# A change to a kernel

A Trainium2 kernel in Tile. Each change is traced through the code before it is run; then its result is given, and at the end why.

## The inputs

From the reference program:

~~~python
D_MODEL = 1024
BATCH = 1
SEQ = 512
DEPTH = 2
N_MIXERS = 2
RMS_EPS = 1e-6
L2_EPS = 1e-6
GDN_HEADS = 8
GDN_DK = 128
GDN_DV = 128
GDN_CONV = 4
GDN_CHUNK = 64
GDN_QK_WIDTH = GDN_HEADS * GDN_DK
GDN_V_WIDTH = GDN_HEADS * GDN_DV
GDN_IN_WIDTH = 2 * GDN_QK_WIDTH + 2 * GDN_V_WIDTH + 2 * GDN_HEADS
DIL_GROUPS = ((128, 1), (512, 4), (2048, 16))
N_DIL_GROUPS = 3
DIL_HEADS_PER_GROUP = 8
DIL_HEAD_DIM = 64
DIL_TOTAL_HEADS = N_DIL_GROUPS * DIL_HEADS_PER_GROUP
DIL_IN_WIDTH = 3 * DIL_TOTAL_HEADS * DIL_HEAD_DIM
DIL_OUT_WIDTH = DIL_HEADS_PER_GROUP * DIL_HEAD_DIM
ALIBI_MAX_BIAS = 8.0
FFN_HIDDEN = -(-8 * D_MODEL // (3 * 256)) * 256
kernel_name = "hybrid_gdn_dilated_swa_swiglu"
_drawn_inputs = setup_inputs
def setup_inputs(seed: int = 0) -> dict:
    key = jax.random.key(seed)
    ks = jax.random.split(key, 16)
    f32 = jnp.float32
    n_a = (DEPTH + 1) // 2
    n_b = DEPTH // 2
    out_scale = (2.0 * DEPTH) ** -0.5
    def nrm(k, shape, scale):
        return jax.random.normal(k, shape, f32) * scale
    def gain(k, shape):
        return 1.0 + 0.02 * jax.random.normal(k, shape, f32)
    dt = jnp.exp(jax.random.uniform(ks[6], (n_a, GDN_HEADS), f32, np.log(1e-3), np.log(1e-1)))
    return {
        "x": nrm(ks[0], (BATCH, SEQ, D_MODEL), 1.0),
        "norm_mix": gain(ks[1], (DEPTH, D_MODEL)),
        "norm_ffn": gain(ks[2], (DEPTH, D_MODEL)),
        "gdn_w_in": nrm(ks[3], (n_a, D_MODEL, GDN_IN_WIDTH), D_MODEL ** -0.5),
        "gdn_conv_w": nrm(ks[4], (n_a, GDN_CONV, 2 * GDN_QK_WIDTH + GDN_V_WIDTH), GDN_CONV ** -0.5),
        "gdn_a_log": jnp.log(jax.random.uniform(ks[5], (n_a, GDN_HEADS), f32, 1.0, 16.0)),
        "gdn_dt_bias": dt + jnp.log(-jnp.expm1(-dt)),
        "gdn_norm_w": gain(ks[7], (n_a, GDN_DV)),
        "gdn_w_out": nrm(ks[8], (n_a, GDN_V_WIDTH, D_MODEL), GDN_V_WIDTH ** -0.5 * out_scale),
        "dil_w_in": nrm(ks[9], (n_b, D_MODEL, DIL_IN_WIDTH), D_MODEL ** -0.5),
        "dil_q_norm": gain(ks[10], (n_b, DIL_HEAD_DIM)),
        "dil_k_norm": gain(ks[11], (n_b, DIL_HEAD_DIM)),
        "dil_w_out": nrm(ks[12], (n_b, DIL_OUT_WIDTH, D_MODEL), DIL_OUT_WIDTH ** -0.5 * out_scale),
        "ffn_w_in": nrm(ks[13], (DEPTH, D_MODEL, 2 * FFN_HIDDEN), D_MODEL ** -0.5),
        "ffn_w_out": nrm(ks[14], (DEPTH, FFN_HIDDEN, D_MODEL), FFN_HIDDEN ** -0.5 * out_scale),
    }
def setup_inputs(seed=0):
    import zlib
    import numpy as np
    out = dict(_drawn_inputs(seed))
    spreads = {}
    factors = {'norm_mix': 4.937,
     'norm_ffn': 4.918,
     'gdn_norm_w': 8.0,
     'dil_q_norm': 8.0,
     'dil_k_norm': 8.0}
    for name, (base, spread) in spreads.items():
        noise = np.random.default_rng([zlib.crc32(name.encode()), seed]).standard_normal(out[name].shape)
        drawn = base * np.exp(spread * noise) if base else spread * noise
        out[name] = __import__('jax').numpy.asarray(drawn.astype(out[name].dtype))
    for name, factor in factors.items():
        out[name] = (out[name] * factor).astype(out[name].dtype)
    return out
~~~

## The kernel

This version passes the check below. Parts that the changes do not touch are left out, as marked.

~~~python
import heapq
import itertools
import math
from contextlib import ExitStack
import numpy as np
import concourse.bass as bass
import concourse.tile as tile
from concourse import mybir
F32 = mybir.dt.float32
F32R = mybir.dt.float32r
I32 = mybir.dt.int32
AF = mybir.ActivationFunctionType
# ... lines 13 to 15 left out
T = 512
D = 1024
KD = D // 128
NCH = T // 128
# ... lines 20 to 25 left out
PAGES = 59
APAGES = 30
SCORES = 16
VALUES = 3
AHEAD = True
# ... lines 31 to 37 stand in the diff
LANES = ((0, 4), (1, 5), (2, 6), (3, 7))
LATENCY = 0.0
ALATENCY = 0.1
PRODUCT = 0.196
KEEP = 0.6
# ... lines 43 to 58 left out
BANKS = {'mm': 2, 'sm': 3, 'ch': 3}
ABANKS = {'mm': 3, 'sm': 2, 'ch': 3}
class Clocked:
    def __init__(self, weave, engine, fixed, per, pointer, near, behind):
        self.weave, self.engine, self.busy = weave, engine, 0.0
        self.fixed, self.per, self.pointer, self.near, self.behind = fixed, per, pointer, near, behind
    def __getattr__(self, op):
        f = getattr(self.engine, op)
        def call(out, *args, **kw):
# ... lines 68 to 70 left out
            self.busy = (max(self.busy, self.weave.now + (PRODUCT if product else 0.0)) + self.fixed
                         + self.pointer * sum(size(v) == 1 for v in reads) + self.per * max(map(size, [out] + reads))
                         + (0.0 if product else self.near))
            return f(out, *args, **kw)
        return call
    def ready(self):
        return max(self.busy + self.behind - self.weave.now, 0.0)
    def next(self):
        return max(self.busy - self.weave.now - KEEP, 0.0)
class Banks:
    def __init__(self, weave, n):
        self.weave, self.free, self.total, self.waiting = weave, n, n, []
    def release(self, after):
        def later():
            yield after
            if self.waiting:
                self.weave.spawn(self.waiting.pop(0))
            else:
                self.free += 1
        self.weave.spawn(later())
class Weave:
    def __init__(self):
        self.now, self.n, self.heap, self.when, self.waiting, self.latency = 0.0, 0, [], {}, {}, LATENCY
# ... lines 94 to 96 left out
    def spawn(self, gen, delay=0.0):
        self.push(self.now + delay, gen)
    def fire(self, key, delay=0.0):
        delay = delay if isinstance(delay, float) else delay.ready() + self.latency
        self.when[key] = self.now + delay
        for gen in self.waiting.pop(key, ()):
            self.push(self.when[key], gen)
    def step(self):
        t, _, gen = heapq.heappop(self.heap)
        self.now = max(self.now, t)
        for y in gen:
            if isinstance(y, float):
                self.push(self.now + y, gen)
            elif isinstance(y, Clocked):
                self.push(self.now + y.ready() + self.latency, gen)
            elif isinstance(y, Banks):
                if y.free:
                    y.free -= 1
                    self.push(self.now, gen)
                else:
                    y.waiting.append(gen)
            elif y in self.when:
                self.push(max(self.now, self.when[y]), gen)
# ... lines 120 to 122 left out
    def run(self, gen):
        for y in gen:
            if isinstance(y, Banks):
                while not y.free:
                    self.step()
                y.free -= 1
            elif y is not None:
                while y not in self.when or self.now < self.when[y]:
                    if y in self.when and (not self.heap or self.heap[0][0] > self.when[y]):
                        self.now = self.when[y]
                        break
                    self.step()
            while self.heap and self.heap[0][0] <= self.now:
                self.step()
# ... lines 137 to 140 left out
class Trunk:
# ... lines 142 to 145 left out
        self.pages = pool("pages", bufs=1)
        self.wp = pool("w", bufs=2)
        self.small = pool("small", bufs=2)
        self.ps = pool("ps", bufs=1, space=PSUM)
        self.dram = pool("dram", bufs=1, space=DRAM)
        nc = tc.nc
        W = self.weave = Weave()
        self.xs, self.hurry = {}, False
        self.kinds = {n: Banks(W, k) for n, k in BANKS.items()}
        self.sm, self.ch, self.main = (self.kinds[n] for n in ("sm", "ch", "mm"))
        self.V = Clocked(W, nc.vector, 0.069, 1.04e-3, 0.061, 0.0, 0.13)
        self.S = Clocked(W, nc.scalar, 0.051, 0.833e-3, 0.093, 0.042, 0.144)
        self.G = Clocked(W, nc.gpsimd, 0.1, 2.2e-3, 0.0, 0.0, 0.075)
    def page(self, dtype=F32):
        return self.pages.tile([128, T], dtype, name="page", bufs=PAGES)
    def bank(self):
        return self.ps.tile([128, T], F32, name="bank", bufs=8)
# ... lines 163 to 166 left out
        have = {n: b.total for n, b in self.kinds.items()}
# ... lines 168 to 174 left out
        V = self.V
# ... lines 176 to 189 left out
        self.S.activation(h, x, AF.Copy, scale=w)
        yield self.S
        self.V.scalar_tensor_tensor(l, x, w, h.bitcast(F32), op0=OP.mult, op1=OP.subtract)
        return h, l
    def fresh(self, n, f, w):
        W, V, S, G = self.weave, self.V, self.S, self.G
# ... lines 196 to 217 left out
    def rms_steps(self, n):
        W, V, S, sm = self.weave, self.V, self.S, self.sm
# ... lines 220 to 230 left out
        rb = self.page()
        S.activation(rb, ss, AF.Copy)
        sm.release(S)
        self.r, self.rb = r, rb
        W.fire(("rb", n), S)
    def together(self, posts, n):
        ps = []
        for _ in posts:
            yield self.main
            ps.append(self.bank())
        w = [next(self.ws) for _ in posts]
        events = [("x", n, k) for k in range(KD)]
        xs = [lambda k=k: self.xs[n, k] for k in range(KD)]
        for k0, k1 in (0, KD - 1), (KD - 1, KD):
            for wi, p in zip(w, ps):
                yield from self.gemm_steps(p, wi, xs, events, k0, k1)
        for p, post in zip(ps, posts):
            self.weave.spawn(post(p))
    def start(self):
        nc, a = self.nc, self.a
        V, S, G, P = nc.vector, nc.scalar, nc.gpsimd, nc.tensor
# ... lines 252 to 259 left out
        for j in ORDER:
            if j == "W":
                next(self.ws)
                arrival += 2 * TILE
                self.weave.fire(("weights", n), arrival)
# ... lines 265 to 268 left out
            else:
                arrival += TILE
                for name in ("in", len(self.x)), ("ready", "raw", len(self.x)):
                    self.weave.fire(name, arrival)
                self.load_x(len(self.x))
        self.ident, self.upper, self.far = (self.cc[:, i * 128:(i + 1) * 128] for i in range(3))
        zero = self.page(F32R)
# ... lines 276 to 278 left out
        one = self.small.tile([128, 1], F32, name="one")
        S.activation(one, self.ones[:, :1], AF.Tanh)
        ps = self.bank()
# ... lines 282 to 290 left out
        W, w = self.weave, self.nmix
        k3 = lambda t: t.rearrange("p (k n) -> p k n", k=KD)
        halves = self.page(F32R)[:, :KD * 4 * H]
        wh, wl = (k3(halves)[:, :, i * 16:(i + 1) * 16] for i in range(2))
        S.activation(wh, k3(wab), AF.Copy)
        V.tensor_sub(wl, k3(wab), wh.bitcast(F32))
        def gates():
            yield self.sm
            self.pab = self.bank()
            for k in range(KD):
                yield "x", "raw", k
                for i, x in enumerate(self.xs["raw", k]):
                    P.matmul(self.pab[:32], lhsT=halves[:, k * 32:(k + 1) * 32], rhs=x, start=k + i == 0,
                             stop=k == KD - 1 and i == 1)
                    W.now += 0.2134
            W.fire(("gates",))
        sums = {}
        def squares(k):
            yield "in", k
            sq = self.page()
# ... lines 311 to 322 left out
            W.fire(("added", k), 0.0)
        def total():
# ... lines 325 to 330 left out
            yield from self.rms_steps(0)
        def highs(n):
            for k in range(KD):
                yield "ready", n, k
                if n == "raw":
                    yield max(RAW + PACE * k - W.now, 0.0)
                yield from self.room(self.S)
                h = self.page(F32R)
                self.S.activation(h, self.x[k], AF.Copy, scale=w[:, k:k + 1])
                self.xs[n, k] = h, self.page(F32R)
                W.fire(("high", n, k), self.S)
        def lows(n):
            for k in range(KD):
                yield "high", n, k
                yield from self.room(self.V)
                h, l = self.xs[n, k]
                self.V.scalar_tensor_tensor(l, self.x[k], w[:, k:k + 1], h.bitcast(F32), op0=OP.mult, op1=OP.subtract)
                W.fire(("x", n, k), self.V)
        def normalised(E, ks):
            yield "rb", 0
            for k in ks:
                yield from self.room(E)
                E.tensor_mul(self.x[k], self.x[k], self.rb)
                W.fire(("ready", 0, k), E)
        W.spawn(gates())
        for n in "raw", 0:
            W.spawn(highs(n))
            W.spawn(lows(n))
        for k in range(KD):
            W.spawn(squares(k), LATE)
        W.spawn(total())
# ... lines 362 to 370 stand in the diff
        n, m = math.prod(rhs.shape[1:]), lhsT.shape[-1]
        self.weave.now += max(2 * n, n + m) * 0.833e-3
    def turn(self, out, in_, ident=None):
        self.nc.tensor.transpose(out, in_, self.ident if ident is None else ident)
        self.weave.now += 0.107
    def gemm_steps(self, ps, w, xs, events=(), k0=0, k1=KD, base=0):
        wh, wl, block = w
        for k in range(k0, k1):
# ... lines 379 to 384 left out
            for i, (lhsT, rhs) in enumerate(((wh, xh), (wh, xl), (wl, xh))):
                self.nc.tensor.matmul(ps, lhsT=lhsT[:, c], rhs=rhs, start=k + i == 0,
                                      stop=k == len(xs) - 1 and i == 2)
                self.weave.now += 0.2134
                if i == 2 and (k - base + 1) * 128 == wh.shape[1]:
                    self.weave.fire(("used", block))
                yield None
    def stream(self, blocks):
        nc, W = self.nc, self.weave
        raws, halves = {}, {}
        def load(i):
            if i < len(blocks):
                src, n = blocks[i]
                raws[i] = self.wp.tile([128, n * 128], F32, name="wraw", bufs=3)
                nc.sync.dma_start(raws[i], src)
        def split(i):
# ... lines 401 to 403 left out
            raw, n = raws.pop(i), blocks[i][1]
# ... lines 405 to 407 left out
            for c in (slice(0, n * 64), slice(n * 64, n * 128)):
                self.S.activation(h[:, c], raw[:, c], AF.Copy)
                yield self.S
                E = self.G if i in POOL else self.V
                yield from self.room(E)
# ... lines 413 to 418 left out
        for i in range(len(blocks)):
# ... lines 420 to 423 left out
            if i + 1 < len(blocks):
                nxt = split(i + 1)
                W.spawn(nxt, 0.3)
            load(i + 3)
            yield *halves.pop(i), i
    def gdn(self):
        nc, tc, a = self.nc, self.tc, self.a
        mat, turn = self.mat, self.turn
        W, V, S, G, sm, chain, main = self.weave, self.V, self.S, self.G, self.sm, self.ch, self.main
        N = NCH * H
        with tc.tile_pool(name="gk", bufs=1) as gk, tc.tile_pool(name="gw", bufs=2) as gw:
# ... lines 435 to 437 left out
            ch = lambda c: slice(c * 128, (c + 1) * 128)
            c3 = lambda t: t.rearrange("p (c h) -> p c h", c=NCH)
            cb = lambda t: t[:, None, :].to_broadcast([128, NCH, H])
# ... lines 441 to 446 left out
            def decays():
                for _ in range(4):
                    yield pages
                t = self.page()
# ... lines 451 to 457 left out
                ps = self.bank()
                turn(ps[:, :128], t[:, :128])
                m4 = lambda t: t.rearrange("p (c j) -> p c j", c=NCH)
                chunk = self.cc[:, 392:396, None].to_broadcast([128, NCH, 128])
                rhs = self.page(F32R)
                V.tensor_copy(m4(rhs)[:64], chunk[:64])
                V.tensor_mul(m4(rhs)[64:], ps[64:, None, :128].to_broadcast([64, NCH, 128]), chunk[64:])
# ... lines 465 to 468 left out
                lhsT = [self.page(F32R) for _ in range(2)]
# ... lines 470 to 474 left out
                W.fire(("span",), G)
# ... lines 476 to 722 left out
            def head(h):
# ... lines 724 to 770 left out
                for c in range(NCH):
# ... lines 772 to 802 left out
                    if state is None:
                        V.tensor_copy(ot[:, ch(c)], pc[:, 384:])
                    else:
                        tmp = gw.tile([128, 128], F32, name="otmp", bufs=4)
                        S.activation(tmp, pc[:, :128], AF.Copy, scale=egc[:, i:i + 1])
                        W.spawn(total(ot[:, ch(c)], tmp, pc[:, 384:], ("total", h, c)))
                    if state is None:
                        chain.release(V)
                    if c < NCH - 1:
                        state = new
                        yield max(ready - W.now, 0.0) + W.latency
# ... lines 814 to 816 left out
                W.spawn(sumsq(ot, own(h, 0), ("o", h)), 0.6)
            def total(out, a, b, key):
# ... lines 819 to 821 left out
                W.fire(key, V)
            def lane(hs):
                yield "solve", hs[0] // 4
                yield STAGGER * (hs[0] % 2)
                for h in hs:
                    yield from head(h)
            def o_scale(hs):
# ... lines 829 to 836 left out
                ro = gw.tile([128, 4 * NCH], F32, name="ro", bufs=4)[:, :len(hs) * NCH]
                yield V
                yield from self.rsqrt(ro, so, gw)
                yield V
                for n, h in enumerate(hs):
                    for c in range(NCH):
                        i = n * NCH + c
                        S.activation(kt[h][:, ch(c)], kt[h][:, ch(c)], AF.Copy, scale=ro[:, i:i + 1])
                    yield S
                    yield sm
                    po = self.bank()
                    for c in range(NCH):
                        turn(po[:, ch(c)], kt[h][:, ch(c)])
                    S.activation(e2[h], po, AF.Copy, scale=hnw)
                    sm.release(S)
                    pages.release(S)
                    W.fire(("t", h), S)
            def gate_job(h):
                yield pages
                yield pages
                yield main
                w = next(self.ws)
                ps = self.bank()
                yield from self.gemm_steps(ps, w, tiles, events)
                def post():
                    z, th = self.page(), self.page()
                    S.activation(th, ps, AF.Tanh, scale=0.5)
                    yield S
                    V.scalar_tensor_tensor(z, th, 1.0, ps, op0=OP.add, op1=OP.mult)
                    main.release(V)
# ... lines 867 to 873 left out
                    oh, ol = self.page(F32R), self.page(F32R)
                    S.activation(oh, z, AF.Copy)
# ... lines 876 to 880 left out
                    W.fire(("os", h), V)
                W.spawn(post())
            def key_job(h):
                for _ in range(3):
                    yield pages
                kT[h], kt[h], e1[h] = (self.page() for _ in range(3))
                yield from conv_job(H + h, kT[h], kt[h], keys(h))
            def value_job(h):
                yield pages
                yield pages
                vbs[h] = self.page()
                yield from conv_job(2 * H + h, vbs[h], self.page(), values(h))
            def query_job(h):
                yield pages
                yield pages
                qTs[h] = self.page()
                yield from conv_job(h, qTs[h], self.page(), queries(h))
            def project_job(fs):
                ps = []
                for f in fs:
                    yield main
                    ps.append(self.bank())
                ws_ = [next(self.ws) for _ in fs]
                xs = [lambda k=k: os_[k] for k in range(KD)]
                events = [("os", k) for k in range(KD)]
# ... lines 906 to 913 stand in the diff
            for h in (0, 4):
                sums[h] = [gw.tile([128, 4, NCH], F32, name=n) for n in ("so", "sqq", "sk")]
            pages = Banks(W, PAGES - 17)
            W.spawn(decay())
            W.spawn(solve())
            for h in (0, 4):
                W.spawn(group(h))
            for hs in SETS:
                W.spawn(o_scale(hs))
            for hs in LANES:
                W.spawn(lane(hs))
            make = {"k": key_job, "v": value_job, "q": query_job, "z": gate_job}
            for j in JOBS.split():
                W.run(make[j[0]](int(j[1])))
            for _ in range(2 * KD):
                pages.release(0.0)
# ... lines 930 to 936 stand in the diff
        nc, V = self.nc, self.V
        late = self.ctx.enter_context(self.tc.tile_pool(name="late", bufs=1))
        tile = lambda n, name, dtype=F32: late.tile([128, n], dtype, name=name)
        dc = tile(512 + 96 + 146 + 2 + 36, "dc")
        nc.sync.dma_start(dc, self.a["dconsts"])
# ... lines 942 to 947 left out
        self.dc = dist, slopes, bones, wqk, eps, dc[:, 756:788], dc[:, 788:792]
    def dilated(self):
        nc, tc, a = self.nc, self.tc, self.a
        mat, turn = self.mat, self.turn
        W, V, S, G, sm, chain, main = self.weave, self.V, self.S, self.G, self.sm, self.ch, self.main
# ... lines 953 to 981 stand in the diff
                V.reciprocal(rr[:, 2], rr[:, 0])
                W.fire(("orders",), V)
            pages, scores, spaces = Banks(W, APAGES), Banks(W, SCORES), Banks(W, VALUES)
            qT, kT, vs, qs, rq, sd, om, pt, os_, done, gm = ({} for _ in range(11))
            w2, free = {}, [ak.tile([128, 2 * NCH * 192], F32, name=f"v{i}") for i in range(VALUES)]
            parts = lambda v: v.rearrange("p (t c u n) -> p t c u n", t=2, c=NCH, u=3)
            for v in free:
                for t in range(2):
                    G.memset(parts(v)[:, t, :, 1], 1.0)
            def finished(key, n):
                done[key] = done.get(key, 0) + 1
                return done[key] == n
            def squares(x, out=lambda t: t):
                sq, sh, sl = self.page(), self.page(F32R), self.page(F32R)
                S.activation(out(sq), x, AF.Square)
                yield S
                S.activation(sh, sq, AF.Copy)
# ... lines 999 to 1002 left out
            def q_post(g, p, ps):
                q = self.page()
                S.activation(plain(q, g), mixed(ps, g), AF.Copy, scale=wqk)
                sq, sh, sl = yield from squares(mixed(ps, g), lambda t: plain(t, g))
                main.release(0.0)
                pages.release(0.0)
                qT[g, p] = q
                qs[g, p] = sh, sl
                W.fire(("q", g, p), G)
# ... lines 1012 to 1018 stand in the diff
                y = self.page()
                yield sm
                pn = self.bank()
                self.nc.tensor.matmul(pn, lhsT=bones[:, :128], rhs=sh, start=True, stop=False)
                self.nc.tensor.matmul(pn, lhsT=bones[:, :128], rhs=sl, start=False, stop=True)
                W.now += 0.427
# ... lines 1025 to 1027 left out
                S.activation(y, y, AF.Exp, scale=-0.5)
# ... lines 1029 to 1031 left out
                sm.release(V)
                yield V
                V.scalar_tensor_tensor(y, sq, -3.0, y, op0=OP.add, op1=OP.mult)
                yield V
                pages.release(0.0)
                V.tensor_mul(t, t, y)
# ... lines 1038 to 1046 stand in the diff
                    if b == 0:
                        yield main
                        ps[c] = self.bank()[:, :256]
                    for k in range(4):
                        if c == 0:
# ... lines 1052 to 1080 stand in the diff
                    post, n = {"q": (q_post, 4), "k": (k_post, 5)}[j[0]]
                    for _ in range(n):
                        yield pages
                    posts.append(lambda ps, f=post, g=int(j[1]), p=int(j[2]): f(g, p, ps))
                yield from self.together(posts, 2)
            def factors(p):
                yield ("orders",)
# ... lines 1088 to 1090 left out
                t = self.bank()
                for g in range(3):
                    for i, s in enumerate(qs[g, p]):
                        self.nc.tensor.matmul(t[:6], lhsT=bones[:, 128 + g * 6:134 + g * 6], rhs=s,
                                              start=g + i == 0, stop=g + i == 3)
                        W.now += 0.2134
                        pages.release(0.0)
                yield pages
                sums = self.page()[:6]
                S.activation(sums, t[:6], AF.Copy)
                yield S
                for c in range(NCH):
                    turn(t[:, c * 6:c * 6 + 6], sums[:, ch(c)], self.ident[:6, :6])
                pages.release(0.0)
                x = aw.tile([128, 3, NCH, 2], F32, name="fx", bufs=3)
                y = aw.tile([128, 3, NCH, 2], F32, name="fy", bufs=3)
# ... lines 1107 to 1112 left out
                yield from self.rsqrt(f(y), f(x), aw)
                yield V
                V.tensor_mul(x, x, y)
                rq[p] = aw.tile([128, 3, NCH, 2], F32, name="rq", bufs=4)
# ... lines 1117 to 1120 left out
                sd[p] = aw.tile([128, 3, NCH, 2], F32, name="sd", bufs=4)
                V.tensor_mul(sd[p], x, slopes(p))
                W.fire(("rq", p), V)
            def to_keys(t, n, key):
                yield chain
                ps = self.bank()
                for c in range(n):
                    turn(ps[:, ch(c)], t[:, ch(c)])
                if key[1] == 2:
                    S.activation(t[:, :n * 128], ps[:, :n * 128], AF.Copy)
# ... lines 1131 to 1136 left out
                pt[key] = t
            def exchange(p, h, i, own):
                t = aw.tile([128, 128], F32, name="placed", bufs=3)
                V.tensor_mul(t.rearrange("p (b n) -> p b n", b=4), place[:, None, :].to_broadcast([128, 4, 32]),
                             own[:, :, None].to_broadcast([128, 4, 32]))
                gm[p, h, i] = t
                W.fire(("max", p, h, i), V)
                yield "max", p, h, 1 - i
                yield sm
                ps = self.bank()
                mat(ps[:, :NCH], gm[p, h, 1 - i], block)
                om[p, h, i] = aw.tile([128, NCH], F32, name=f"om{i}", bufs=8)
# ... lines 1149 to 1151 left out
            def near(p, h):
# ... lines 1153 to 1156 left out
                mx = aw.tile([128, NCH], F32, name="mx0", bufs=8)
                for bs in ((0, 1), (2, 3)):
                    yield scores
                    yield sm
                    ps = self.bank()
                    t = aw.tile([128, T], F32, name="pp", bufs=SCORES)
                    o = 0
                    spans = []
                    for b in bs:
                        k0 = max(b - 1, 0)
                        n = (b + 1 - k0) * 128
                        mat(ps[:, o:o + n], qT[0, p][f, ch(b)], kT[0, p][f, k0 * 128:(b + 1) * 128])
# ... lines 1169 to 1178 left out
                if finished((p, "near"), 2):
# ... lines 1180 to 1183 left out
                W.spawn(near_rest(p, h, mx, ts)) if AHEAD else (yield from near_rest(p, h, mx, ts))
            def near_rest(p, h, mx, ts):
                yield from exchange(p, h, 0, mx)
                for i, (t, spans) in enumerate(ts):
                    for b, o, n in spans:
                        S.activation(t[:, o:o + n], t[:, o:o + n], AF.Exp, bias=om[p, h, 0][:, b:b + 1],
                                     scale=rq[p][:, 0, b, h:h + 1])
# ... lines 1191 to 1194 left out
            def far(p, h):
                f = slice(h * 64, (h + 1) * 64)
                yield "rq", p
                mx = aw.tile([128, 2, NCH], F32, name="mx12", bufs=8)
                ts = []
                for g in (1, 2):
# ... lines 1201 to 1203 left out
                    ps = self.bank()
                    t = aw.tile([128, T], F32, name="pp", bufs=SCORES)
                    for c in range(NCH):
                        mat(ps[:, ch(c)], qT[g, p][f, ch(c)], kT[g, p][f, ch(c)])
                    for c in range(NCH):
                        V.scalar_tensor_tensor(t[:, ch(c)], dist[g], sd[p][:, g, c, h:h + 1], ps[:, ch(c)],
# ... lines 1210 to 1212 left out
                    V.reduce_max(mx[:, g - 1], seg(t), axis=AX)
# ... lines 1214 to 1222 left out
                W.spawn(far_rest(p, h, mx[:, 0], ts)) if AHEAD else (yield from far_rest(p, h, mx[:, 0], ts))
            def far_rest(p, h, mx, ts):
                yield from exchange(p, h, 1, mx)
                for g, t in zip((1, 2), ts):
                    for c in range(NCH):
                        S.activation(t[:, ch(c)], t[:, ch(c)], AF.Exp, bias=om[p, h, 1][:, c:c + 1],
                                     scale=rq[p][:, g, c, h:h + 1])
                        yield S.next()
                    yield S
                    yield from to_keys(t, NCH, (p, g, h, 1))
                W.fire(("far", p, h), 0.0)
            def value(p, h):
                yield "near", p, h
# ... lines 1236 to 1239 left out
                po = self.bank()
                def value(g, c):
                    v, t = vs[g, p]
                    return v[:, (t * NCH + c) * 192 + h * 64:][:, :128]
                for c in range(NCH):
                    for g in (1, 2):
                        mat(po[:, ch(c)], value(g, c), pt[p, g, h, 1][:, ch(c)], c == 0 and g == 1, False)
                    yield 0.1
                pieces = [pt[p, i, h, 0][:, ch(c)] for i in range(2) for c in range(3 + i)]
                for t, (b, kb) in zip(pieces, ((0, 0), (1, 0), (1, 1), (2, 1), (2, 2), (3, 2), (3, 3))):
                    mat(seg(po)[:, :, b * 32:(b + 1) * 32], value(0, kb), t, False, b == kb == 3)
# ... lines 1251 to 1254 left out
                if finished((p, "value"), 2):
                    spaces_free(vs[1, p][0], 1)
                    spaces_free(vs[0, p][0], 2)
                n, d = slice(h * 64, h * 64 + 64), slice(64 - h * 64, 128 - h * 64)
                if finished((p, "first"), 1):
                    for _ in range(4):
                        yield pages
                    pt[p] = self.page(), self.page()
                    W.fire(("room", p), 0.0)
                yield "room", p
                y, o = pt[p]
                S.activation(y[n], po[d], AF.Ln)
                yield S
                S.activation(y[n], y[n], AF.Exp, scale=-1.0)
# ... lines 1269 to 1276 left out
                if finished((p, "out"), 2):
                    oh, ol = self.page(F32R), self.page(F32R)
                    S.activation(oh, o, AF.Copy)
# ... lines 1280 to 1284 left out
                    W.fire(("out", p), V)
            def spaces_free(v, n):
                if finished((id(v), tuple(k for k in vs if vs[k][0] is v)), n):
                    free.append(v)
                    spaces.release(0.0)
            def project_job(fs):
                ps = []
                for f in fs:
                    yield main
                    ps.append(self.bank())
                for f in fs:
                    if f % 2 == 0:
                        w2[f] = w2[f + 1] = next(self.ws)
                tiles = [lambda k=k: os_[k] for k in range(4)]
                events = [("out", k) for k in range(4)]
                for k0, k1 in (0, 3), (3, 4):
# ... lines 1301 to 1307 stand in the diff
                for p in range(4):
                    for s in steps.split():
                        yield from {"n": near, "f": far}[s[0]](p, int(s[1]))
            self.nc.scalar.preload_act_table_set("natural_log_exp_and_others")
            self.divide(ABANKS)
            W.latency = ALATENCY
            W.spawn(orders())
            for p in range(4):
                W.spawn(factors(p))
                for h in range(2):
                    W.spawn(value(p, h))
            for steps in DLANES:
# ... lines 1320 to 1326 stand in the diff
                if i == 0:
                    self.divide(FBANKS)
            W.latency = LATENCY
    def ffn(self, layer):
        nc, W, V, S, G, main = self.nc, self.weave, self.V, self.S, self.G, self.main
        n = 2 * layer + 1
        self.divide(FBANKS)
        with self.tc.tile_pool(name=f"f{layer}", bufs=1) as fp:
            gs, hs = {}, {}
            def gate(j, ps):
                yield "rb", n
                g = self.page()
                V.tensor_mul(g, ps, self.rb)
                main.release(V)
# ... lines 1341 to 1343 left out
                W.fire(("g", n, j), S)
            def up(j, ps):
                yield "rb", n
                u = self.page()
                V.tensor_mul(u, ps, self.rb)
                main.release(V)
                yield V
                yield "g", n, j
                G.tensor_mul(u, u, gs.pop(j))
                yield G
                hh = self.page(F32R)
                hl = fp.tile([128, T], F32R, name="hl", bufs=KF)
                S.activation(hh, u, AF.Copy)
# ... lines 1357 to 1359 left out
                W.fire(("h", n, j), V)
            def project_job(f):
                yield main
                ps = self.bank()
                events = [("h", n, k) for k in range(KF)]
                tiles = [lambda k=k: hs[k] for k in range(KF)]
                for k0, k1 in FOUT:
                    yield from self.gemm_steps(ps, next(self.ws), tiles, events, k0, k1, k0)
                V.tensor_add(self.x[f], self.x[f], ps)
                main.release(V)
                W.spawn(self.store(f) if layer else self.fresh(2, f, self.nmix[:, KD:]))
            for j in range(KF):
                posts = [lambda ps, j=j: gate(j, ps), lambda ps, j=j: up(j, ps)]
                for group in [posts] if j == 0 else [[i] for i in posts]:
                    W.run(self.together(group, n))
            for f in range(KD):
                W.run(project_job(f))
    def store(self, f):
        yield self.V
        self.nc.sync.dma_start(self.out[:, f * T:(f + 1) * T], self.x[f])
def weights(a):
    first = {"k": H, "v": 2 * H, "q": 0, "z": 3 * H}
    gdn = [a["w0"][first[j[0]] + int(j[1])] for j in JOBS.split()] + [a["w0o"][f] for f in range(KD)]
# ... lines 1383 to 1390 stand in the diff
                     + [(a[f"fout{n}"][f][:, k0 * 128:k1 * 128], k1 - k0) for f in range(KD) for k0, k1 in FOUT])
    return gdn + ffn(0) + dil + out + ffn(1)
def build(ctx, tc, a, out, upto=99):
    t = Trunk(ctx, tc, a, out)
    with tc.manual_schedule():
# ... lines 1396 to 1404 left out
        else:
            for f in range(KD):
                t.weave.spawn(t.store(f), 2.0)
        t.weave.finish()
def blocks(w):
    k, f = w.shape
    return np.ascontiguousarray(w.reshape(k // 128, 128, f // 128, 128).transpose(2, 1, 0, 3)).reshape(f // 128, 128, k)
def features(v):
    v = np.asarray(v)
    return np.ascontiguousarray(v.reshape(-1, 128).T)
def layout(i):
    i = {k: np.asarray(v) for k, v in i.items()}
# ... lines 1417 to 1422 stand in the diff
    convw = np.ascontiguousarray(i["gdn_conv_w"][0].reshape(4, 24, 128).transpose(2, 1, 0)).reshape(128, 96)
    rep = lambda v: np.broadcast_to(v, (128, H))
    a["params"] = np.concatenate([features(i["norm_mix"]), features(i["norm_ffn"]), convw, rep(i["gdn_a_log"][0]),
                                  rep(i["gdn_dt_bias"][0]), features(i["gdn_norm_w"])], axis=1)
    a["w0o"] = blocks(i["gdn_w_out"][0])
    wi = i["ffn_w_in"]
    a["fin"] = np.ascontiguousarray(
        np.stack([blocks(wi[n]).reshape(2, KF, 128, D).transpose(1, 0, 2, 3) for n in range(2)]))
    for n in range(2):
        a[f"fout{n}"] = blocks(i["ffn_w_out"][n])
    w = i["dil_w_in"][0]
# ... lines 1434 to 1442 stand in the diff
    ident = np.eye(128)
    upper = p[:, None] <= p[None, :]
    late = np.where(p[:, None] > p[None, :], 1e30, 0.0)
    heads = p[:, None] % H == np.arange(H)[None, :]
    chunks = p[:, None] // H % NCH == np.arange(NCH)[None, :]
# ... lines 1448 to 1454 stand in the diff
    d2 = np.where((d >= 0) & (d % 4 == 0), 4 * d, far)
    head = lambda pair: np.arange(3)[:, None, None] * 8 + 2 * pair + np.arange(2)[None, None, :]
    slopes = [np.broadcast_to(-(2.0 ** (-8.0 * (head(pair) + 1) / 24)), (3, NCH, 2)).reshape(-1) for pair in range(4)]
    slopes = np.broadcast_to(np.concatenate(slopes), (128, 96))
    same = (p[:, None] // 64 == p[None, :] // 64) / 64.0
    which = [np.where(np.arange(6) // 2 == g, p[:, None] // 64 == np.arange(6) % 2, 0) for g in range(3)]
    table = np.concatenate([d0, d1, d2, slopes, same] + which, axis=1).astype(np.float32)
    place = p[:, None] % 32 == np.arange(32)[None, :]
    block = p[:, None] // 32 == np.arange(4)[None, :]
    places = np.concatenate([place, block], axis=1).astype(np.float32)
    norms = [np.tile(i[n][0], 2)[:, None] for n in ("dil_q_norm", "dil_k_norm")]
    a["dconsts"] = np.concatenate([table] + norms + [places], axis=1)
    return a
def kernel(**inputs):
    import concourse.bacc as bacc
    from concourse.bass_utils import run_bass_kernel_spmd
    arrays = layout(inputs)
    nc = bacc.Bacc("TRN2", target_bir_lowering=False, num_devices=1)
    a = {k: nc.dram_tensor("in_" + k, v.shape, F32, kind="ExternalInput").ap() for k, v in arrays.items()}
    out = nc.dram_tensor("out_y", (128, KD * T), F32, kind="ExternalOutput").ap()
# ... lines 1475 to 1479 stand in the diff
~~~

## The check

Each version is built for the chip and then run in the instruction-level simulator with its race detector on. The run must end, and the outputs must be finite and agree with the reference within bounds. A version can fail by a data race, a semaphore race, a deadlock, NaN or inf, wrong values, a read of memory that it has not written, or a refusal by the build. The simulator fills memory that was never written with NaN and refuses most reads of bytes that still belong to an earlier tile. Tile gives a tile its slot at its first write; tiles of one tag take their slots in the order in which the code first writes them, while other ready work may be reordered; a deadlock over slots is found when the kernel is built.

## Change 1, to the kernel above

~~~diff
--- before.py
+++ after.py
@@ -31,7 +31,7 @@
 LAST = ((0, 1, 2), (3,), (4,), (5,), (6,), (7,))
 FBANKS = {'mm': 6, 'sm': 2, 'ch': 0}
 LBANKS = {'mm': 3, 'sm': 2, 'ch': 3}
-DJOBS = 'k12 q21 q00 k20 k22 k13 k11 q10 q02 q20 k21 u0 q11 k02 v0 k00 q01 q22 v1 k10 k01 q12 q13 q23 k03 q03 k23 u1 v2 v3'
+DJOBS = 'k12 q21 q00 k20 k22 k13 k11 q10 q02 q20 k21 u0 u1 q11 k02 v0 k00 q01 q22 v1 k10 k01 q12 q13 q23 k03 q03 k23 u2 u3 v2 v3'
 DLANES = ('n0', 'n1', 'f0 f1')
 JOBS = 'k2 k1 k0 k7 k3 k4 k5 q4 k6 z1 v5 v6 v1 v0 z6 q5 v2 q0 q3 q1 z0 v4 q6 q2 v3 q7 v7 z3 z2 z4 z5 z7'
 SETS = ((0,), (1,), (2,), (3,), (4,), (5,), (6,), (7,))
@@ -362,9 +362,9 @@
         on_pool = NORM
         W.spawn(normalised(self.G, on_pool))
         W.spawn(normalised(self.V, [k for k in range(KD) if k not in on_pool]))
-    def load_x(self, k):
+    def load_x(self, k, name="x"):
         t = self.page()
-        self.nc.sync.dma_start(t, self.a["x"][:, k * T:(k + 1) * T])
+        self.nc.sync.dma_start(t, self.a[name][:, k * T:(k + 1) * T])
         self.x.append(t)
     def mat(self, out, lhsT, rhs, start=True, stop=True):
         self.nc.tensor.matmul(out, lhsT=lhsT, rhs=rhs, start=start, stop=stop)
@@ -906,8 +906,9 @@
                 for k0, k1 in (0, KD - 1), (KD - 1, KD):
                     for w, p in zip(ws_, ps):
                         yield from self.gemm_steps(p, w, xs, events, k0=k0, k1=k1)
+                seg = lambda t: t.rearrange("p (r n) -> p r n", r=4)
                 for f, p in zip(fs, ps):
-                    V.tensor_add(self.x[f], self.x[f], p)
+                    V.tensor_add(seg(self.x[f]), seg(self.x[f]), p.rearrange("p (n r) -> p r n", r=4))
                     main.release(V)
                     W.spawn(self.fresh(1, f, self.nffn[:, :KD]))
             sums, os_, span, spent = {}, {}, [], []
@@ -930,7 +931,7 @@
             W.run(pages for _ in range(KD))
             self.x = []
             for k in range(KD):
-                self.load_x(k)
+                self.load_x(k, "xr")
             for fs in ((0, 1), (2,), (3,), (4,), (5,), (6,), (7,)):
                 W.run(project_job(fs))
     def dconst(self):
@@ -953,29 +954,25 @@
         AX = mybir.AxisListType.X
         HB = NCH * 2
         ch = lambda c: slice(c * 128, (c + 1) * 128)
-        by4 = lambda t: t.rearrange("p (n r) -> p r n", r=4)
         seg = lambda t: t.rearrange("p (r n) -> p r n", r=4)
-        mixed = lambda t, g: by4(t) if g else t.rearrange("p (b n r) -> p b r n", b=4, r=4)
-        plain = lambda t, g: seg(t) if g else t.rearrange("p (b r n) -> p b r n", b=4, r=4)
+        mixed = lambda t, g: t if g else t.rearrange("p (r b n) -> p b r n", b=4, r=4)
+        plain = lambda t, g: t if g else t.rearrange("p (b r n) -> p b r n", b=4, r=4)
         with tc.tile_pool(name="ak", bufs=1) as ak, tc.tile_pool(name="aw", bufs=2) as aw:
             dist, slopes, bones, wqk, eps, place, block = self.dc
             fac = lambda i: rr[:, i].rearrange("p (g c) -> p g c", g=3)[:, :, :, None].to_broadcast([128, 3, NCH, 2])
             rr = ak.tile([128, 3, 12], F32, name="rr")
             def orders():
                 yield "rb", 2
+                V.tensor_copy(rr[:, 0, NCH:].rearrange("p (g c) -> p g c", g=2),
+                              self.r[:, None, :].to_broadcast([128, 2, NCH]))
+                t = aw.tile([128, 128], F32, name="placed", bufs=3)
+                V.tensor_mul(t.rearrange("p (b n) -> p b n", b=4), place[:, None, :].to_broadcast([128, 4, 32]),
+                             self.r[:, :, None].to_broadcast([128, 4, 32]))
+                yield V
                 yield sm
                 pr = self.bank()
-                for r in range(4):
-                    mat(pr[r * 32:(r + 1) * 32, :NCH], by4(self.ident)[:, r], self.r)
+                mat(pr[:, :NCH], t, block)
                 V.tensor_copy(rr[:, 0, :NCH], pr[:, :NCH])
-                yield V
-                t = aw.tile([128, 128], F32, name="placed", bufs=3)
-                V.tensor_mul(t.rearrange("p (b n) -> p b n", b=4), place[:, None, :].to_broadcast([128, 4, 32]),
-                             rr[:, 0, :NCH, None].to_broadcast([128, 4, 32]))
-                yield V
-                mat(pr[:, :NCH], t, block)
-                V.tensor_copy(rr[:, 0, NCH:].rearrange("p (g c) -> p g c", g=2),
-                              pr[:, None, :NCH].to_broadcast([128, 2, NCH]))
                 sm.release(V)
                 yield V
                 V.scalar_tensor_tensor(rr[:, 1], rr[:, 0], 1.0 / 64, rr[:, 0], op0=OP.mult, op1=OP.mult)
@@ -1012,7 +1009,7 @@
             def k_post(g, p, ps):
                 t = self.page()
                 yield "rb", 2
-                V.tensor_mul(t if g == 0 else seg(t), ps if g == 0 else by4(ps), self.rb if g == 0 else by4(self.rb))
+                V.tensor_mul(plain(t, g), mixed(ps, g), mixed(self.rb, g))
                 main.release(V)
                 yield V
                 sq, sh, sl = yield from squares(t)
@@ -1038,9 +1035,9 @@
                 pages.release(V)
                 kT[g, p] = t
                 W.fire(("k", g, p), V)
-            def v_job(kind, i):
+            def v_job(i):
                 yield spaces
-                v, near, ps = free.pop(0), kind == "u", {}
+                v, ps = free.pop(0), {}
                 blocks = [next(self.ws) for _ in range(2)]
                 for c, b in (0, 0), (0, 1), (1, 0), (1, 1), (2, 0), (3, 0), (2, 1), (3, 1):
                     wh, wl, n = blocks[b]
@@ -1052,29 +1049,46 @@
                             yield "x", 2, b * 4 + k
                         xh, xl = self.xs[2, b * 4 + k]
                         for t, (x, w) in enumerate(((xh, wh), (xl, wh), (xh, wl))):
-                            self.nc.tensor.matmul(ps[c], lhsT=x[:, ch(c)] if near else by4(x)[:, c],
-                                                  rhs=w[:, k * 256:(k + 1) * 256],
+                            self.nc.tensor.matmul(ps[c], lhsT=x[:, ch(c)], rhs=w[:, k * 256:(k + 1) * 256],
                                                   start=b + k + t == 0, stop=b == 1 and k == 3 and t == 2)
-                            W.now += 0.107
+                            W.now += 0.12
                         if c == 3 and k == 3:
                             W.fire(("used", n))
                         if k % 2:
                             yield None
                     if b:
-                        W.spawn(v_post(near, i, c, ps[c], v))
-            def v_post(near, i, c, ps, v):
-                if near:
-                    yield "rb", 2
-                else:
-                    yield ("orders",)
+                        W.spawn(v_post(i, c, ps[c], v))
+            def v_post(i, c, ps, v):
+                yield "rb", 2
                 S.activation(parts(v)[:, :, c, ::2], ps.rearrange("p (t h n) -> p t h n", t=2, h=2), AF.Copy,
-                             scale=self.r[:, c:c + 1] if near else rr[:, 0, 4 + c:5 + c])
+                             scale=self.r[:, c:c + 1])
                 main.release(S)
                 if c == NCH - 1:
                     for t in range(2):
-                        key = (0, 2 * i + t) if near else (1 + t, i)
-                        vs[key] = v, t
-                        W.fire(("v", *key), S)
+                        vs[1 + t, i] = v, t
+                        W.fire(("v", 1 + t, i), S)
+            def u_job(i):
+                if i % 2 == 0:
+                    yield spaces
+                    v = free.pop(0)
+                    vs[0, i], vs[0, i + 1] = (v, 0), (v, 1)
+                yield pages
+                yield from self.together([lambda ps: u_post(i, ps)], 2)
+            def u_post(i, ps):
+                v, t = vs[0, i]
+                yield "rb", 2
+                y = self.page()
+                V.tensor_mul(plain(y, 0), mixed(ps, 0), mixed(self.rb, 0))
+                main.release(V)
+                yield V
+                yield sm
+                pt = self.bank()
+                for c in range(NCH):
+                    turn(pt[:, ch(c)], y[:, ch(c)])
+                S.activation(parts(v)[:, t, :, ::2], pt.rearrange("p (c h n) -> p c h n", c=NCH, h=2), AF.Copy)
+                sm.release(S)
+                pages.release(S)
+                W.fire(("v", 0, i), S)
             def job(names):
                 posts = []
                 for j in names:
@@ -1301,7 +1315,7 @@
                     for f, p in zip(fs, ps):
                         yield from self.gemm_steps(p, w2[f], tiles, events, k0=k0, k1=k1, base=f % 2 * -4)
                 for f, p in zip(fs, ps):
-                    V.tensor_add(by4(self.x[f]), by4(self.x[f]), seg(p))
+                    V.tensor_add(self.x[f], self.x[f], p)
                     main.release(V)
                     W.spawn(self.fresh(3, f, self.nffn[:, KD:]))
             def lane(steps):
@@ -1320,7 +1334,7 @@
                 W.spawn(lane(steps))
             jobs = DJOBS.split()
             for names in [jobs[:2]] + [[j] for j in jobs[2:]]:
-                W.run(job(names) if names[0][0] in "qk" else v_job(names[0][0], int(names[0][1])))
+                W.run(job(names) if names[0][0] in "qk" else {"u": u_job, "v": v_job}[names[0][0]](int(names[0][1])))
             self.divide(LBANKS)
             for i, fs in enumerate(LAST):
                 W.run(project_job(fs))
@@ -1383,8 +1397,8 @@
     dil = []
     for j in DJOBS.split():
         i = int(j[-1])
-        dil += [a["dqk"]["qk".index(j[0]) * 12 + int(j[1]) * 4 + i]] if j[0] in "qk" else \
-            [a["dv"]["uv".index(j[0]) * 2 + i, b] for b in range(2)]
+        dil += [a["dqk"]["qk".index(j[0]) * 12 + int(j[1]) * 4 + i]] if j[0] in "qk" else [a["du"][i]] if j[0] == "u" \
+            else [a["dv"][i, b] for b in range(2)]
     gdn, dil = ([(w, KD) for w in ws] for ws in (gdn, dil))
     out = [(a["dwo"][i], KD) for i in range(KD // 2)]
     ffn = lambda n: ([(a["fin"][n, j, i], KD) for j in range(KF) for i in range(2)]
@@ -1417,6 +1431,7 @@
     a = {}
     x = i["x"][0]
     a["x"] = np.ascontiguousarray(x.reshape(T, KD, 128).transpose(2, 1, 0)).reshape(128, KD * T)
+    a["xr"] = np.ascontiguousarray(a["x"].reshape(128, KD, 128, 4).transpose(0, 1, 3, 2)).reshape(128, KD * T)
     w = i["gdn_w_in"][0]
     a["w0"] = blocks(w[:, :4 * D])
     a["wab"] = np.ascontiguousarray(w[:, 4 * D:].reshape(KD, 128, 2 * H).transpose(1, 0, 2)).reshape(128, KD * 2 * H)
@@ -1434,9 +1449,9 @@
     a["dqk"] = blocks(w[:, :2 * 1536])
     v = lambda c: np.ascontiguousarray(c.reshape(2, 4, 128, 256).transpose(0, 2, 1, 3)).reshape(2, 128, D)
     w = w[:, 2 * 1536:]
-    near = [v(w[:, i * 256:(i + 1) * 256]) for i in range(2)]
+    a["du"] = blocks(w[:, :512])
     w = w.reshape(D, 3, 4, 128)
-    a["dv"] = np.stack(near + [v(w[:, 1:, i].reshape(D, 256)) for i in range(4)])
+    a["dv"] = np.stack([v(w[:, 1:, i].reshape(D, 256)) for i in range(4)])
     w = blocks(i["dil_w_out"][0])
     a["dwo"] = np.ascontiguousarray(w.reshape(4, 2, 128, T).transpose(0, 2, 1, 3)).reshape(4, 128, 2 * T)
     p = np.arange(128)
@@ -1448,7 +1463,7 @@
     a["consts"] = np.concatenate([ident, upper, late, heads, chunks], axis=1).astype(np.float32)
     far = 1e20
     q = p % 32 * 4 + p // 32
-    d = q[:, None] - p[None, :]
+    d = q[:, None] - q[None, :]
     d0 = np.concatenate([np.where(d <= 0, d + 128, far), np.where(d >= 0, d, far)], axis=1)
     d = p[:, None] - p[None, :]
     d1 = np.where(d >= 0, 4 * d, far)
@@ -1475,5 +1490,5 @@
     with tile.TileContext(nc) as tc, ExitStack() as ctx:
         build(ctx, tc, a, out)
     r = run_bass_kernel_spmd(nc, [{"in_" + k: v for k, v in arrays.items()}], core_ids=[0])
-    y = r.results[0]["out_y"].reshape(128, KD, T).transpose(2, 1, 0).reshape(1, T, D)
+    y = r.results[0]["out_y"].reshape(128, KD, 4, 128).transpose(3, 2, 1, 0).reshape(1, T, D)
     return np.ascontiguousarray(y)
~~~

### Trace

1. The hunks, in order.
 - `DJOBS`: jobs u0 to u3 instead of u0 and u1.
 - `load_x`: a name argument, page tiles, DRAM input `a[name]`.
 - GDN `project_job`: the residual add reads PSUM bank `p` through `(n r)`.
 - Reload from `"xr"`: eight pages.
 - `mixed`, `plain`, `orders`: `by4` goes; `rr`, tag `placed`, one sm bank.
 - `k_post`: reads `self.rb` and `ps` through `mixed`.
 - `v_job`, `v_post`: dilated groups only; lhsT is contiguous, scale is `self.r`.
 - `u_job`, `u_post`: new; one page, one main bank, one sm bank, half of a value tile.
 - Dilated `project_job`: plain add. Dispatch: `u_job`.
 - `weights`, `layout`: `du`, smaller `dv`, `xr`, a new `d` for `d0`. `kernel`: output order.

2. Input order. `a["x"]` columns are k*512+t. Reshaping to (128, KD, 128, 4) splits t = 4n+r, and transpose (0,1,3,2) puts it at r*128+n. Token 5 (n=1, r=1) lands at 129. The GDN add writes `seg(self.x[f])[p,r,n]`, which is column r*128+n, and reads `p.rearrange("p (n r) -> p r n")`, column 4n+r. Both name token 4n+r. The PSUM operand is a strided fp32 read by VectorE, which the Trainium skill's PSUM page allows at any element-aligned address; only one input is in PSUM. `"xr"` is in `arrays`, so the `nc.dram_tensor` loop declares it with kind ExternalInput before the DMA reads it.

3. The first FFN, `fresh` and the rms sums treat each column alone or sum over features, so the order passes through them. `self.r[p,c]` now stands for column c*128+p, i.e. n=p, residue c.

4. `orders`. Is `rr` right for both layouts? Groups 1 and 2 use residue chunks, so `rr[:, 0, NCH:]` = `self.r` repeated is [128,2,4] from [128,1,4] by broadcast. For group 0 the column is b*128+r*32+n. The product is t[p, 32b'+n'] = (p%32==n')*r[p,b'], and `mat(pr[:, :NCH], t, block)` sums over p with p//32==c, giving pr[32b'+n', c] = r[32c+n', b'].
 Wanted at partition 32r+n, block b: residue column r*128+32b+n, which is r[32b+n, r]. With b'=r and c=b they match. Row 37, block 2: r=1, n=5, needs r[69,1]; the sum selects p=69, b'=1. `pr` rows 0 to 127 are all written because `t` is 128 wide. `exchange` uses the same map, which is its own inverse, so the maxima still move both ways.

5. The removed `yield V` between two products in `pr`: does a read lose its order? Only one matmul now writes `pr`, and Tile tracks the read after it. `yield` steers emission only. The `placed` tag keeps shape [128,128] and bufs=3. sm is acquired once and released once.

6. `q_post` and `k_post`, group 0. `mixed` reads `(r b n) -> b r n`, steps 32, 128, 1; `plain` writes `(b r n)`. q and k therefore share partition/column order 32r+n inside block b, time 128b+4n+r. Shape is [128,4,4,32]: three free dims, within the 3-D patterns of the tensor-tensor layout that the Trainium skill's DVE operand page names. For g>0 both are identity. In `k_post` the `rb` factor is permuted as `ps` is, one operand in PSUM, one in SBUF.

7. Mask. Scores are [query, key] per `mat(ps, qT, kT)`. `q = p % 32 * 4 + p // 32` is the time at position p, so `d = q[:, None] - q[None, :]` is query time minus key time. The previous block takes d+128 where d<=0, distances up to 128; own block d>=0. As the keys are now permuted, this change is required, and it is there. `d1`, `d2` recompute `d` from `p` and are unaffected.

8. `u_post` values. The gemm gives [feature, token]; `y` is in block order scaled by `rb`; `turn` on each chunk gives [key 32r+n, 128 features] in `pt[:, ch(c)]`. The copy writes `parts(v)[:, t, :, ::2]`, shape [128,4,2,64], from `(c h n)`, [128,4,2,64]. `value(0, kb)` reads (t*4+c)*192+h*64 for 128 columns: features beside the ones column. The key order agrees with `pt[p, i, h, 0]`, transposed scores. The inner name `pt` is local to `u_post`. `self.r` scaling is replaced by `rb`, so nothing is scaled twice.

9. `v_job`. Chunk c of x in residue order is tokens of residue c, what `by4(x)[:, c]` gave. Scale `self.r[:, c:c+1]` is that chunk's. `yield "rb", 2` suffices since `rms_steps` sets `self.r` before firing. Layout of `dv[i]` is (2,128,D), two blocks popped; `("used", n)` fires at c=3,k=3 for both b.

10. Weight order. `weights` gives one block for each u, two for each v, in `DJOBS` order; `together` pops one for `[lambda ps: ...]`. du = blocks(w[:, :512]) is (4,128,1024), block i holding heads 2i and 2i+1, group 0. The total of u blocks stays 4 (2*2 before, 4*1 now), so the stream length holds.

11. Can the three value tiles deadlock? u0 takes A, u1 none, v0 B, v1 C. u2 waits in `yield spaces`. By then q/k of pair 0 (q00 k00 q10 k10 q20 k20), v0 and u0 are emitted, so value(0) ends and frees B. Pair 1 has q01 k01 q11 k11 q21 k21, u1 and v1: it frees C and A. u2 takes one, v2 and v3 two.
 The count in `spaces_free` keys on the tuple of `vs` entries for that tile. `vs[0,i]` and `vs[0,i+1]` are set together in `u_job`, so value(0) and value(1) see ((0,0),(0,1)) and count to 2; on reuse of B the tuple is the same for pairs 2 and 3 and differs from the earlier one. No early free.

12. Page tokens. `u_job` yields one page, `u_post` makes one (`y`) and releases one. At u2 all 24 q and k pages exist if none were freed, but pair 0 must have ended for its space, returning pages; out pages are 4 per pair. Pairs 2 and 3 hold 12, outs of pairs 0 and 1 hold 8: 20 below 30. `rb` lives until u3 instead of k23, one page, and `rms_steps(3)` comes only after the later v and project jobs.

13. Banks. `u_post` holds main until `main.release(V)`, then sm until `sm.release(S)`; it never waits for main while holding sm. Tokens and `bank()` calls match. The start/stop group in `together` is the one q and k use, on a fresh bank; four transposes follow each other into one bank, nothing accumulates, so the has_written clearing does no harm.

14. Output. Dilated add: `p` was residue order under `seg(p)`, and x now is too. The host reshapes (128,KD,4,128) and transposes (3,2,1,0) to [n,r,k,p], time 4n+r, feature 128k+p. The `value` waits for `("v", g, p)` are in omitted lines; `u_post` fires the same key name `("v", 0, i)` as before.

15. Weighing: order, masks, scales, tokens and stream counts all agree. The riskiest new access is the group 0 value tile, filled by two jobs and freed by a count; the line `vs[0, i], vs[0, i + 1] = (v, 0), (v, 1)` closes it. A leftover `by4` in an omitted line cannot be excluded, yet nothing printed shows one. The forecast is a pass.

Verdict before the run: it passes the check (chance of passing: 90 in 100).

### Result

The version passed the check. It also gave the right result on a Trainium2 chip.

## Why change 1 passed

A near version was refused by the build:

~~~text
AssertionError: matmul: the stationary operand (lhsT) lowers to [[512, 128], [128, 4], [1, 32]], which must be a [K, M] pattern with exactly one free dimension (got 3 dims including the partition dim); slice or rearrange lhsT so its free dims merge (the compiler back end: "RHS AP can only have one free dimension")
  line 1400, in build: t.dilated()
  line 1321, in dilated: W.run(job(names) if names[0][0] in "qk" else v_job(names[0][0], int(names[0][1])))
  line 124, in run: for y in gen:
  line 1053, in v_job: self.nc.tensor.matmul(ps[c], lhsT=inblock(x, c) if near else x[:, ch(c)],
~~~

From that version to this one:

~~~diff
--- before.py
+++ after.py
@@ -32,5 +32,5 @@
 FBANKS = {'mm': 6, 'sm': 2, 'ch': 0}
 LBANKS = {'mm': 3, 'sm': 2, 'ch': 3}
-DJOBS = 'k12 q21 q00 k20 k22 k13 k11 q10 q02 q20 k21 u0 q11 k02 v0 k00 q01 q22 v1 k10 k01 q12 q13 q23 k03 q03 k23 u1 v2 v3'
+DJOBS = 'k12 q21 q00 k20 k22 k13 k11 q10 q02 q20 k21 u0 u1 q11 k02 v0 k00 q01 q22 v1 k10 k01 q12 q13 q23 k03 q03 k23 u2 u3 v2 v3'
 DLANES = ('n0', 'n1', 'f0 f1')
 JOBS = 'k2 k1 k0 k7 k3 k4 k5 q4 k6 z1 v5 v6 v1 v0 z6 q5 v2 q0 q3 q1 z0 v4 q6 q2 v3 q7 v7 z3 z2 z4 z5 z7'
@@ -958,5 +958,4 @@
         mixed = lambda t, g: t if g else t.rearrange("p (r b n) -> p b r n", b=4, r=4)
         plain = lambda t, g: t if g else t.rearrange("p (b r n) -> p b r n", b=4, r=4)
-        inblock = lambda t, c: t.rearrange("p (r b n) -> p b r n", b=4, r=4)[:, c]
         with tc.tile_pool(name="ak", bufs=1) as ak, tc.tile_pool(name="aw", bufs=2) as aw:
             dist, slopes, bones, wqk, eps, place, block = self.dc
@@ -1037,7 +1036,7 @@
                 kT[g, p] = t
                 W.fire(("k", g, p), V)
-            def v_job(kind, i):
+            def v_job(i):
                 yield spaces
-                v, near, ps = free.pop(0), kind == "u", {}
+                v, ps = free.pop(0), {}
                 blocks = [next(self.ws) for _ in range(2)]
                 for c, b in (0, 0), (0, 1), (1, 0), (1, 1), (2, 0), (3, 0), (2, 1), (3, 1):
@@ -1051,8 +1050,7 @@
                         xh, xl = self.xs[2, b * 4 + k]
                         for t, (x, w) in enumerate(((xh, wh), (xl, wh), (xh, wl))):
-                            self.nc.tensor.matmul(ps[c], lhsT=inblock(x, c) if near else x[:, ch(c)],
-                                                  rhs=w[:, k * 256:(k + 1) * 256],
+                            self.nc.tensor.matmul(ps[c], lhsT=x[:, ch(c)], rhs=w[:, k * 256:(k + 1) * 256],
                                                   start=b + k + t == 0, stop=b == 1 and k == 3 and t == 2)
-                            W.now += 0.107
+                            W.now += 0.12
                         if c == 3 and k == 3:
                             W.fire(("used", n))
@@ -1060,18 +1058,36 @@
                             yield None
                     if b:
-                        W.spawn(v_post(near, i, c, ps[c], v))
-            def v_post(near, i, c, ps, v):
-                if near:
-                    yield ("orders",)
-                else:
-                    yield "rb", 2
+                        W.spawn(v_post(i, c, ps[c], v))
+            def v_post(i, c, ps, v):
+                yield "rb", 2
                 S.activation(parts(v)[:, :, c, ::2], ps.rearrange("p (t h n) -> p t h n", t=2, h=2), AF.Copy,
-                             scale=rr[:, 0, c:c + 1] if near else self.r[:, c:c + 1])
+                             scale=self.r[:, c:c + 1])
                 main.release(S)
                 if c == NCH - 1:
                     for t in range(2):
-                        key = (0, 2 * i + t) if near else (1 + t, i)
-                        vs[key] = v, t
-                        W.fire(("v", *key), S)
+                        vs[1 + t, i] = v, t
+                        W.fire(("v", 1 + t, i), S)
+            def u_job(i):
+                if i % 2 == 0:
+                    yield spaces
+                    v = free.pop(0)
+                    vs[0, i], vs[0, i + 1] = (v, 0), (v, 1)
+                yield pages
+                yield from self.together([lambda ps: u_post(i, ps)], 2)
+            def u_post(i, ps):
+                v, t = vs[0, i]
+                yield "rb", 2
+                y = self.page()
+                V.tensor_mul(plain(y, 0), mixed(ps, 0), mixed(self.rb, 0))
+                main.release(V)
+                yield V
+                yield sm
+                pt = self.bank()
+                for c in range(NCH):
+                    turn(pt[:, ch(c)], y[:, ch(c)])
+                S.activation(parts(v)[:, t, :, ::2], pt.rearrange("p (c h n) -> p c h n", c=NCH, h=2), AF.Copy)
+                sm.release(S)
+                pages.release(S)
+                W.fire(("v", 0, i), S)
             def job(names):
                 posts = []
@@ -1319,5 +1335,5 @@
             jobs = DJOBS.split()
             for names in [jobs[:2]] + [[j] for j in jobs[2:]]:
-                W.run(job(names) if names[0][0] in "qk" else v_job(names[0][0], int(names[0][1])))
+                W.run(job(names) if names[0][0] in "qk" else {"u": u_job, "v": v_job}[names[0][0]](int(names[0][1])))
             self.divide(LBANKS)
             for i, fs in enumerate(LAST):
@@ -1382,6 +1398,6 @@
     for j in DJOBS.split():
         i = int(j[-1])
-        dil += [a["dqk"]["qk".index(j[0]) * 12 + int(j[1]) * 4 + i]] if j[0] in "qk" else \
-            [a["dv"]["uv".index(j[0]) * 2 + i, b] for b in range(2)]
+        dil += [a["dqk"]["qk".index(j[0]) * 12 + int(j[1]) * 4 + i]] if j[0] in "qk" else [a["du"][i]] if j[0] == "u" \
+            else [a["dv"][i, b] for b in range(2)]
     gdn, dil = ([(w, KD) for w in ws] for ws in (gdn, dil))
     out = [(a["dwo"][i], KD) for i in range(KD // 2)]
@@ -1434,7 +1450,7 @@
     v = lambda c: np.ascontiguousarray(c.reshape(2, 4, 128, 256).transpose(0, 2, 1, 3)).reshape(2, 128, D)
     w = w[:, 2 * 1536:]
-    near = [v(w[:, i * 256:(i + 1) * 256]) for i in range(2)]
+    a["du"] = blocks(w[:, :512])
     w = w.reshape(D, 3, 4, 128)
-    a["dv"] = np.stack(near + [v(w[:, 1:, i].reshape(D, 256)) for i in range(4)])
+    a["dv"] = np.stack([v(w[:, 1:, i].reshape(D, 256)) for i in range(4)])
     w = blocks(i["dil_w_out"][0])
     a["dwo"] = np.ascontiguousarray(w.reshape(4, 2, 128, T).transpose(0, 2, 1, 3)).reshape(4, 128, 2 * T)
~~~

The change stores tokens residue first: the GDN add writes `seg(self.x[f])`, the reload uses `"xr"`, and the output is unpermuted on the host. Dilated chunks then become contiguous, but the near group still wants keys in order 32r+n inside time block c. That is the easiest place to break, because those 128 columns are now four runs of 32 spaced 128 apart.

The near version gave them straight to the PE as `lhsT=inblock(x, c)`. The message shows `[[512, 128], [128, 4], [1, 32]]` and states the deciding rule: a stationary operand has exactly one free dimension. The 128-step and 1-step dims cannot merge.

The passing version deletes `inblock`. `u_job` makes the values feature-major through `together`. `u_post` reorders them with `V.tensor_mul(plain(y, 0), mixed(ps, 0), mixed(self.rb, 0))`, where VectorE takes the three free dims. It then transposes `y[:, ch(c)]`, a contiguous slice, and ScalarE copies the result into the value tile. `v_job` keeps only `x[:, ch(c)]`. The old kernel's `by4(x)[:, c]` was strided too, but with one free dim of step 4.

The weights follow: `du` gives one block per u job, `dv` two per v job. Masks and `rr` use the same order, so values agree with transposed scores.

The trace in hindsight. Steps 8 and 10 decided it: key order of the value tile, and one `du` block per u job. Step 12 is false in "20 below 30": only pair 0 was shown to have ended, so pair 1's six q and k pages belong in the count, giving 18 + 8 = 26, with the `sh`, `sl` pages of `qs` still uncounted. The pass settles that doubt for this schedule.

No step tested the stationary operand against the one-free-dimension rule; step 1 merely notes that `lhsT` is contiguous, and step 8 passes over the slice `y[:, ch(c)]`. Steps 14 and 15 rested on left-out lines for the `value` waits and for any leftover `by4`; the pass settles both.

To carry over. When a change of token order turns a matmul's `lhsT` slice into several runs, write out its lowered pattern and check that the free dims merge into one. If they do not, look for the reordering in a VectorE or ScalarE pass before the PE reads it.
